# A change to a kernel

A Trainium2 kernel in Tile for eight cores. Each change is traced through the code before it is run; then its result is given, and at the end why.

## The inputs

From the reference program:

~~~python
D_MODEL = 1024
BATCH = 1
SEQ = 256
DEPTH = 2
CTX_LEN = 256
GRID_W = 64
EPS = 1e-6
CONV_W = D_MODEL // 4
CONV_K = 31
MLSTM_DH = 64
MLSTM_W = D_MODEL // 4
MLSTM_HEADS = MLSTM_W // MLSTM_DH
MLSTM_CHUNK = 64
DIFF_DH = 64
DIFF_DV = 2 * DIFF_DH
DIFF_W = D_MODEL // 2
DIFF_HEADS = DIFF_W // DIFF_DV
MIX_W = CONV_W + MLSTM_W + DIFF_W
Q_BLOCK = 128
ROPE_BASE = 10000.0
AXIS_ROT = DIFF_DH // 2
IN_SIZES = (2 * CONV_W, MLSTM_W, MLSTM_W, MLSTM_W, MLSTM_W, 4 * MLSTM_HEADS, 2 * DIFF_HEADS * DIFF_DH, 2 * DIFF_HEADS * DIFF_DH, DIFF_W)
IN_W = sum(IN_SIZES)
PEER_HEADS = 8
PEER_DK = 128
N_KEYS = 128
N_EXPERTS = N_KEYS * N_KEYS
PEER_TOPK = 16
TOKEN_BLOCK = 128
kernel_name = "hybrid_conv_mlstm_diffattn_peer_block"
_drawn_inputs = setup_float32
def setup_float32(seed: int = 0) -> dict:
    key = jax.random.key(0)
    ks = jax.random.split(key, 24)
    f32 = jnp.float32
    def nrm(k, shape, scale):
        return jax.random.normal(k, shape, f32) * scale
    gate_offset = jnp.array([0.0, 3.0, 0.0, 3.0], f32)[None, :, None]
    return {
        "x": nrm(ks[0], (BATCH, SEQ, D_MODEL), 1.0),
        "c": nrm(ks[1], (BATCH, D_MODEL), 1.0),
        "ctx": nrm(ks[2], (BATCH, CTX_LEN, D_MODEL), 1.0),
        "c_ctx": nrm(ks[3], (D_MODEL,), 1.0),
        "ada_w": nrm(ks[4], (DEPTH, D_MODEL, 6 * D_MODEL), 0.5 * D_MODEL ** -0.5),
        "ada_b": nrm(ks[5], (DEPTH, 6 * D_MODEL), 0.02),
        "norm1_g": 1.0 + nrm(ks[6], (DEPTH, D_MODEL), 0.02),
        "norm2_g": 1.0 + nrm(ks[7], (DEPTH, D_MODEL), 0.02),
        "w_in": nrm(ks[8], (DEPTH, D_MODEL, IN_W), D_MODEL ** -0.5),
        "conv_w": nrm(ks[9], (DEPTH, CONV_K, 1, CONV_W), CONV_K ** -0.5),
        "conv_b": nrm(ks[10], (DEPTH, CONV_W), 0.02),
        "conv_ln_g": 1.0 + nrm(ks[11], (DEPTH, CONV_W), 0.02),
        "conv_ln_b": nrm(ks[12], (DEPTH, CONV_W), 0.02),
        "mlstm_gate_b": gate_offset + nrm(ks[13], (DEPTH, 4, MLSTM_HEADS), 0.5),
        "mlstm_norm_g": 1.0 + nrm(ks[14], (DEPTH, MLSTM_DH), 0.02),
        "diff_lambda": nrm(ks[15], (DEPTH, 4, DIFF_DH), 0.1),
        "diff_norm_g": 1.0 + nrm(ks[16], (DEPTH, DIFF_DV), 0.02),
        "w_out": nrm(ks[17], (DEPTH, MIX_W, D_MODEL), MIX_W ** -0.5),
        "peer_wq": nrm(ks[18], (DEPTH, D_MODEL, PEER_HEADS * PEER_DK), D_MODEL ** -0.5),
        "peer_keys": nrm(ks[19], (DEPTH, PEER_HEADS, 2, N_KEYS, PEER_DK // 2), (PEER_DK // 2) ** -0.5),
        "peer_u": nrm(ks[20], (DEPTH, N_EXPERTS, D_MODEL), D_MODEL ** -0.5),
        "peer_v": nrm(ks[21], (DEPTH, N_EXPERTS, D_MODEL), PEER_HEADS ** -0.5),
        "final_g": 1.0 + nrm(ks[22], (D_MODEL,), 0.02),
    }
def setup_float32(seed=0):
    import zlib
    import numpy as np
    out = dict(_drawn_inputs(seed))
    spreads = {}
    factors = {'norm1_g': 5.138,
     'norm2_g': 4.378,
     'conv_b': 7.519,
     'conv_ln_g': 8.0,
     'conv_ln_b': 8.0,
     'mlstm_norm_g': 8.0,
     'diff_lambda': 8.0,
     'diff_norm_g': 7.298,
     'final_g': 2.828}
    for name, (base, spread) in spreads.items():
        noise = np.random.default_rng([zlib.crc32(name.encode()), seed]).standard_normal(out[name].shape)
        drawn = base * np.exp(spread * noise) if base else spread * noise
        out[name] = jnp.asarray(drawn.astype(out[name].dtype))
    for name, factor in factors.items():
        out[name] = (out[name] * factor).astype(out[name].dtype)
    return out
def setup_inputs():
    return {k: jnp.asarray(v).astype(jnp.bfloat16) for k, v in setup_float32(0).items()}
~~~

## The kernel

This version passes the check below. Parts that the changes do not touch are left out, as marked.

~~~python
import math
import numpy as np
import ml_dtypes
from concourse import mybir
import concourse.bass as bass
from concourse.kernels.custom_comms.mesh import (
    tile_mesh_allgather_device,
    tile_mesh_alltoall_device,
)
A = mybir.AluOpType
AF = mybir.ActivationFunctionType
AX = mybir.AxisListType
f32 = mybir.dt.float32
bf = mybir.dt.bfloat16
f16 = mybir.dt.float16
# ... lines 16 to 31 left out
def host_consts():
    c = {}
    fl = np.zeros((8, 128, 40), np.float32)
# ... lines 35 to 37 left out
    for r in range(8):
        h, s = r // 2, r % 2
        ff, fb = float(s == 0), float(s == 1)
        fl[r, :, 0] = ff
        fl[r, :, 1] = fb
        fl[r, :, 2] = (p // 32 == r % 4)
        fl[r, :, 3] = (p // 64 == h % 2)
        fl[r, :, 4] = -ff / 32
        fl[r, :, 5] = -fb / 32
        fl[r, :, 6 + 2 * s * 4 + h] = 1.0
        fl[r, :, 22 + (2 * s + 1) * 4 + h] = 1.0
        em[r] = (p[:, None] % 32 == p[None, :] % 32) * (p[None, :] // 32 == r % 4)
        for j in range(2):
            src = 128 * j + p[:, None]
            t = np.arange(256)[None, :]
            ok = (src <= t) if s == 0 else (src >= t)
            mk[r, :, j, :] = np.where(ok, 0.0, -1e30)
    c["fl"] = fl
# ... lines 56 to 72 left out
    for a0, na, nb in CAND:
        for a in range(a0, a0 + na):
            for b in range(nb):
# ... lines 76 to 79 left out
    pk = np.concatenate([c["fl"], rep8(c["rope"]), rep8(c["swp"]), w(rep8(c["code"])), w(c["em"]), w(c["mk"])], -1)
# ... lines 81 to 88 left out
def _kernel(tc, ins, outs):
    nc = tc.nc
    V, S, T, G = nc.vector, nc.scalar, nc.tensor, nc.gpsimd
    hc = host_consts()
    con = {k: nc.inline_tensor(v, name="cst_" + k) for k, v in hc.items()}
    ld = nc.sync.dma_start
    with tc.sbuf_pool(name="cp", bufs=1) as C, tc.sbuf_pool(name="wp", bufs=1) as W, \
# ... lines 96 to 99 left out
        def pu(dt=f32, w=512):
            return PS.tile([128, w], dt, name="pu", tag="pu", bufs=2)
        def fr(dt=f32, w=512):
            return F.tile([128, w], dt, name="fr", tag="fr")
        def fh(dt=f32, w=256):
            return F.tile([128, w], dt, name="fh", tag="fh", bufs=14)
        def sm(w, dt=f32):
            nb = w * (4 if dt in (f32, i32) else 2)
            return M.tile([128, w], dt, name="sm%d" % nb, tag="sm%d" % nb)
        def wt(shape, dt, name, tag, bufs=None):
            return W.tile(shape, dt, name=name, tag=tag, **({"bufs": bufs} if bufs else {}))
# ... lines 111 to 129 left out
        def a2a(src):
            send([src], rearrange="R P S F -> S P R F")
        modT = [None, None]
        def mod_begin(l):
            modT[l] = C.tile([128, 48, 2], f32, name="modT%d" % l)
# ... lines 135 to 137 left out
        crow = C.tile([16, 128], bf, name="crow")
        nc.scalar.dma_start(out=crow[0:8, :], in_=ins["c_ctx"][:].rearrange("(k p) -> k p", p=128))
        nc.scalar.dma_start(out=crow[8:16, :], in_=ins["c"][:, :].rearrange("o (k p) -> (o k) p", p=128))
        cwr = C.tile([32, 2, 32], bf, name="cwr")
        G.memset(cwr[:], 0.0)
        ident = C.tile([128, 128], bf, name="ident")
        nc.scalar.dma_start(out=ident[:], in_=con["id"][:, :])
        xin = M.tile([64, 1024], bf, name="xin", tag="ust", bufs=3)
        ada = {}
        gb = C.tile([128, 32], bf, name="gb")
        dl = C.tile([128, 512], bf, name="dl")
        def load_ada(l, q, gate=None):
            t = wt([128, 4, 768], bf, "ada", "GR", 2)
# ... lines 151 to 153 left out
            ld(out=t[:], in_=ins["ada_w"][l, 512 * q:512 * q + 512, :].rearrange("(k p) c -> p k c", p=128))
        load_ada(0, 0)
        ld(out=xin[0:32, :], in_=ins["ctx"][0, :, :])
        ld(out=xin[32:64, :], in_=ins["x"][0, :, :])
        load_ada(0, 1)
        pid = nc.sync.partition_id()
        rows = C.tile([98, 128], bf, name="rows")
        G.memset(rows[:], 0.0)
        zer1 = C.tile([128, 1], f32, name="zer1")
        G.memset(zer1[:], 0.0)
        eps = C.tile([128, 1], f32, name="eps")
        G.memset(eps[:], 1e-6)
        onesb = C.tile([128, 128], bf, name="onesb")
        G.memset(onesb[:], 1.0 / 128)
        one1 = C.tile([128, 1], f32, name="one1")
        G.memset(one1[:], 1.0)
        RO = {}
        pos = [0]
        def addrows(key, ap2d, eng=G):
# ... lines 173 to 178 left out
        abr = C.tile([12, 128], bf, name="abr")
        G.dma_start(out=abr[:], in_=ins["ada_b"][:, :].rearrange("l (k p) -> (l k) p", p=128))
# ... lines 181 to 186 left out
        G.dma_start(out=rows[64:66, 0:32], in_=ins["conv_b"][:, :])
        RO["cb"] = 64
        G.dma_start(out=rows[96:98, 0:64], in_=ins["mlstm_norm_g"][:, :])
        RO["mng"] = 96
        wins = [None, None]
        NWC = 560
        head = pid // 2
        def load_win(l):
            w = slot9([128, 8, NWC], bf, "win", ("W0", "B2b")[l])
            wi = ins["w_in"]
            def part(c0, start, n, reps=1, step=0):
                if reps == 1:
                    src = wi[l, :, bass.ds(start, n) if not isinstance(start, int) else slice(start, start + n)]
                    ld(out=w[:, :, c0:c0 + n], in_=src.rearrange("(k p) c -> p k c", p=128))
# ... lines 201 to 207 stand in the diff
            wins[l] = w
            def rest(gate=None):
                if gate is not None:
                    gate(w[0:1, 0, 320:321])
                part(320, head * 128 + 2576, 128)
                part(448, pid * 32, 32, 2, 256)
                part(512, pid * 32 + 1280, 32)
            return rest
        flt = C.tile([128, 40], f32, name="flt")
        fl = flt[:]
        ld(out=flt[:], in_=con["pk"][bass.ds(pid, 1), :, 0:40].rearrange("o p k -> (o p) k"))
        win_rest = load_win(0)
        wifs = [None, None]
        def make_wif(l):
            tg = fh()
            tv = tg[:, 0:256].rearrange("p (k q c) -> p k q c", q=2, c=16)
            for q in range(2):
                V.tensor_tensor(tv[:, :, q], wins[l][:, :, 544:560],
                                bc(fl[:, 6 + 16 * q:22 + 16 * q].unsqueeze(1), [128, 8, 16]), A.mult)
            ws = sm(16)
            V.tensor_reduce(ws[:].rearrange("p (k q) -> p k q", q=2), tv, AX.X, A.add)
            wif = wt([128, 8, 128], bf, "wif", "wif")
            G.tensor_copy(wif[:].rearrange("p k (q c) -> p k q c", q=2),
                          bc(ws[:].rearrange("p (k q) -> p k q", q=2).unsqueeze(3), [128, 8, 2, 64]))
            wifs[l] = wif
        pkt = C.tile([128, 1054], f32, name="pkt")
        rope = pkt[:, 40:552].rearrange("p (z t) -> p z t", z=2)
        swp = pkt[:, 552:680]
        code = pkt[:, 680:734].bitcast(i32)
        em = pkt[:, 734:798].bitcast(bf)
        mkt = pkt[:, 798:1054].bitcast(bf).rearrange("p (j t) -> p j t", j=2)
        def after(ap):
            return lambda dst: G.tensor_copy(dst, ap)
        keyr = [None, None]
        def load_keys(l, gate=None):
            keyr[l] = wt([128, 8, 2, 64], bf, "keyr", "keyr")
            if gate is not None:
                gate(keyr[l][0:1, 0, 0, 0:1])
            for p_ in range(2):
                ld(out=keyr[l][:, :, p_, :], in_=ins["peer_keys"][l, :, p_, :, :].rearrange("h n d -> n h d"))
        wo = [None, None]
        wq = {}
        def load_wo(l, gate=None):
            a = wt([128, 4, 1024], bf, "woa", "B2a")[:]
            if l == 0:
                b = slot9([128, 4, 1024], bf, "wob", "B2b")
            else:
                b = wt([128, 4, 1024], bf, "wob", "X2")[:]
# ... lines 256 to 258 left out
            for q in range(4):
                ld(out=wo[l][q // 2][:, 2 * (q % 2):2 * (q % 2) + 2, :],
                   in_=ins["w_out"][l, 256 * q:256 * q + 256, :].rearrange("(k p) c -> p k c", p=128))
        def load_wq(l, gate=None):
            for q in range(2):
                t = wt([128, 4, 1024], bf, "wq", WQ_TAG[l][q])
                if gate is not None and q == 0:
                    gate(t[0:1, 0, 0:1])
                for z in range(2):
                    r0 = 512 * q + 256 * z
                    ld(out=t[:, 2 * z:2 * z + 2, :],
# ... lines 270 to 275 left out
        def load_v(l, q, gate=None):
            t = wt([128, 16, 256], bf, "Vw", V_TAG[l][q])
            if gate is not None:
                gate(t[0:1, 0, 0:1])
            for z in range(2):
                ld(out=t[:, 8 * z:8 * z + 8, :],
# ... lines 282 to 288 left out
        def u_load(l, upto):
            while uld[l] < min(upto, 16):
                i = uld[l]
                st = M.tile([128, 1024], bf, name="ust", tag="ust", bufs=3)
                ld(out=st[:], in_=ins["peer_u"][l, 128 * i:128 * i + 128, :])
                ust[l, i] = st[:]
                uld[l] += 1
        def u_load4(l, tag, gate=None):
            i = uld[l]
            ublk.update(range(i, i + 4))
            st = wt([128, 4, 1024], bf, "ustx", tag)
            if gate is not None:
                gate(st[0:1, 0, 0:1])
            for z in range(2):
                r0 = 128 * i + 256 * z
                ld(out=st[:, 2 * z:2 * z + 2, :],
# ... lines 305 to 308 left out
        def u_fill(l, n, engs="VS"):
            for _ in range(n):
# ... lines 311 to 313 left out
                if UT[l] is None:
                    UT[l] = wt([128, 8, 2048], bf, "UT", "UT")
                u_load(l, i + 1)
                unext[l] += 1
                pt = pu(bf, 1024)
                for k in range(8):
                    T.transpose(pt[:, 128 * k:128 * k + 128], ust[l, i][:, 128 * k:128 * k + 128], ident[:])
                dst = UT[l][:, :, 128 * i:128 * i + 128]
                src = pt[:].rearrange("p (k j) -> p k j", k=8)
                if engs[i % len(engs)] == "V":
                    V.tensor_copy(dst, src)
                else:
                    S.activation(dst, src, AF.Copy)
                if i not in ublk:
                    u_load(l, uld[l] + 1)
        cp_ = pu(bf, 1024)
        T.transpose(cp_[:, 0:16], crow[:], ident[0:16, 0:16])
        cT = C.tile([128, 16], f32, name="cT")
        V.tensor_copy(cT[:], cp_[:, 0:16])
        abT = C.tile([128, 12], f32, name="abT")
        sg = C.tile([128, 16], f32, name="sg")
        S.activation(sg[:], cT[:], AF.Exp, scale=-1.0)
        V.tensor_scalar(sg[:], sg[:], 1.0, None, A.add)
        V.reciprocal(sg[:], sg[:])
        V.tensor_tensor(sg[:], sg[:], cT[:], A.mult)
        s4 = C.tile([128, 4, 8], f16, name="s4")
        sgv = sg[:].rearrange("p (v k) -> p v k", v=2)
        V.tensor_copy(s4[:, 0:2, :], sgv)
        V.tensor_tensor(s4[:, 2:4, :], sgv, s4[:, 0:2, :], A.subtract)
        xT = C.tile([128, 2, 8, 32], f32, name="xT")
        xp = pu(bf, 1024)
        for k in range(8):
            T.transpose(xp[:, 64 * k:64 * k + 64], xin[:, 128 * k:128 * k + 128], ident[0:64, 0:64])
        V.tensor_copy(xT[:].rearrange("p h k u -> p k h u"), xp[:, 0:512].rearrange("p (k h u) -> p k h u", k=8, h=2))
        ion = C.tile([128, 128], i32, name="ion")
        G.iota(ion[:], pattern=[[1, 128]], base=0, channel_multiplier=0)
        ix = C.tile([128, 128, 8], f16, name="ix")
        G.tensor_copy(ix[:], bc(ion[:].unsqueeze(2), [128, 128, 8]))
        bd = C.tile([128, 128], bf, name="bd")
        G.memset(bd[:], 0.0)
        G.memset(bd[0:64, 0:64], 1.0 / 64)
# ... lines 355 to 364 stand in the diff
        G.tensor_copy(id16[:], ident[:])
        vec = C.tile([128, 98], f32, name="vec")
        def vcol(key, l, n):
            return vec[:, RO[key] + l * n:RO[key] + (l + 1) * n]
        def rsq(out, in_, scale, n):
            t = sm(n)
            S.activation(t[:], in_, AF.Ln, scale=scale, bias=eps[:])
            S.activation(out, t[:], AF.Exp, scale=-0.5)
        def pstat(xv, nh, eng="S"):
            NT = 32 * nh
            sq = fr(bf, 1024)
# ... lines 376 to 380 left out
            pss = pu()
# ... lines 382 to 390 left out
        modc = [C.tile([128, 6, 2], f32, name="mod%d" % l) for l in range(2)]
        def mod_mm(l):
            pm = pu()
            for ct in range(6):
                for k in range(8):
                    T.matmul(pm[:, 4 * ct:4 * ct + 4], lhsT=ada[l, k // 4][:, k % 4, 128 * ct:128 * ct + 128],
                             rhs=s4[:, :, k], start=(k == 0), stop=(k == 7))
            mod = modc[l]
            pv = pm[:, 0:24].rearrange("p (c v) -> p c v", v=4)
            V.tensor_tensor(mod[:], pv[:, :, 0:2], bc(abT[:, 6 * l:6 * l + 6].unsqueeze(2), [128, 6, 2]), A.add)
            V.tensor_tensor(mod[:], pv[:, :, 2:4], mod[:], A.add)
            gather([mod[:].rearrange("p c v -> p (c v)")])
        def warm(n):
            b = pu()
            for _ in range(n):
                T.matmul(b[:].rearrange("p (a b) -> p a b", b=8), lhsT=id16[:], rhs=ix[:, 0:64, :], start=True, stop=True)
        def mchunk(l, m):
            return modT[l][:, 8 * m:8 * m + 8, :].rearrange("p k v -> p v k")
        A1 = [None, None]
        A2 = [None, None]
        def make_A(l, which=(0, 1)):
            for q, (nm, lst, m) in enumerate((("n1", A1, 1), ("n2", A2, 4))):
                if q not in which:
                    continue
                t = C.tile([128, 2, 8], f32, name="A_%s%d" % (nm, l))
                V.scalar_tensor_tensor(t[:], mchunk(l, m), 1.0, bc(vcol(nm, l, 8).unsqueeze(1), [128, 2, 8]),
# ... lines 417 to 431 stand in the diff
        V.tensor_copy(rows[64:66, 32:128].rearrange("p (g c) -> p g c", g=3), bc(rows[64:66, 0:32].unsqueeze(1), [2, 3, 32]))
        V.tensor_copy(rows[96:98, 64:128], rows[96:98, 0:64])
        vp = pu(bf, 1024)
        T.transpose(vp[:, 0:98], rows[:], ident[0:98, 0:98])
        V.tensor_copy(vec[:], vp[:, 0:98])
        warm(10)
        hTt = {}
        for hf in range(2):
            hTt[0, hf] = wt([128, 8, 2, 8, 32], f16, "hT", H_TAG[0][hf])
        begin([hTt[0, hf][:, :, a].rearrange("p r k u -> p r (k u)") for hf in range(2) for a in range(2)])
        CW = [None, None]
        cbm = C.tile([128, 2], f32, name="cbm")
        def make_conv():
            cw4 = sm(256, bf)
            pc = pu()
            for l in range(2):
                G.tensor_copy(cw4[0:32, 128 * l:128 * l + 128].rearrange("p (g c) -> p g c", g=4),
                              bc(cwr[:, l, :].unsqueeze(1), [32, 4, 32]))
                T.matmul(pc[:, 32 * l:32 * l + 32], lhsT=cw4[0:32, 128 * l:128 * l + 128], rhs=ident[0:32, 0:32],
                         start=True, stop=True)
            wsel = sm(16)
            for g in range(4):
                V.tensor_copy(wsel[32 * g:32 * g + 32, :].rearrange("p (l j) -> p l j", l=2),
                              pc[32 * g:32 * g + 32, 0:64].rearrange("p (l j g) -> p l j g", l=2, g=4)[:, :, :, g])
            for l in range(2):
                CW[l] = wt([128, 8, 128], bf, "CW", "CW%d" % l)
                V.tensor_tensor(CW[l][:], bc(em.unsqueeze(1), [128, 8, 128]),
                                bc(wsel[:, 8 * l:8 * l + 8].unsqueeze(2), [128, 8, 128]), A.mult)
        gsel = C.tile([128, 4, 16], f32, name="gsel")
        ifb = C.tile([128, 4], f32, name="ifb")
        nlam = C.tile([128, 2], f32, name="nlam")
        gd = C.tile([128, 2], f32, name="gd")
        def make_ifb():
            V.tensor_scalar(cbm[:], vec[:, RO["cb"]:RO["cb"] + 2], fl[:, 2:3], None, A.mult)
            for l in range(2):
                for q in range(2):
                    V.tensor_tensor(gsel[:, 2 * l + q, :], gb[:, 16 * l:16 * l + 16],
                                    fl[:, 6 + 16 * q:22 + 16 * q], A.mult)
            V.tensor_reduce(ifb[:], gsel[:], AX.X, A.add)
        def make_small():
            lpr = fh()
# ... lines 473 to 475 left out
            V.tensor_reduce(lsum[:], lpr[:].rearrange("p (a d) -> p a d", a=4), AX.X, A.add)
            lex = sm(4)
            S.activation(lex[:], lsum[:], AF.Exp)
            for l in range(2):
                li = 0.8 - 0.6 * math.exp(-0.3 * l)
                V.tensor_tensor(nlam[:, l:l + 1], lex[:, 2 * l + 1:2 * l + 2], lex[:, 2 * l:2 * l + 1], A.subtract)
                V.tensor_scalar(nlam[:, l:l + 1], nlam[:, l:l + 1], -li, None, A.add)
                V.tensor_scalar(gd[:, l:l + 1], vcol("dng", l, 1), 1.0 - li, None, A.mult)
        KT = [None, None]
        def make_keys(l):
            KT[l] = wt([128, 8, 128], bf, "KT", "KT")
            kp = pu(bf, 1024)
            for h in range(8):
                T.transpose(kp[:, 128 * h:128 * h + 128], keyr[l][:, h, :, :].rearrange("p a d -> p (a d)"), ident[:])
            S.activation(KT[l][:], kp[:].rearrange("p (h n) -> p h n", h=8), AF.Copy)
        def mod_hl(xnv, nh, h0, Am, shc, hi, lo):
            for h in range(nh):
                V.tensor_tensor(xnv[:, h], xnv[:, h], bc(Am[:, h0 + h].unsqueeze(2), [128, 8, 32]), A.mult)
                V.tensor_tensor(xnv[:, h], xnv[:, h], bc(shc[:, h0 + h].unsqueeze(2), [128, 8, 32]), A.add)
                S.activation(hi[:, h], xnv[:, h], AF.Copy)
                V.tensor_tensor(lo[:, h], xnv[:, h], hi[:, h], A.subtract)
        def modnorm(xv, nh, h0, Am, shc, hi, lo):
            xa = fr()
            xav = xa[:, 0:256 * nh].rearrange("p (h k u) -> p h k u", k=8, u=32)
            sq = fr(bf, 1024)
# ... lines 501 to 505 left out
            pss = pu()
# ... lines 507 to 515 left out
            for h in range(nh):
                V.tensor_tensor(xav[:, h], xav[:, h], bc(rv[:, h].unsqueeze(1), [128, 8, 32]), A.mult)
                V.tensor_tensor(xav[:, h], xav[:, h], bc(shc[:, h0 + h].unsqueeze(2), [128, 8, 32]), A.add)
                S.activation(hi[:, h], xav[:, h], AF.Copy)
            for h in range(nh):
                V.tensor_tensor(lo[:, h], xav[:, h], hi[:, h], A.subtract)
        hs0 = wt([128, 2, 2, 8, 32], f16, "hs", "GS", 2)
        make_A(0, (0,))
        mod_hl(xnv, 2, 0, A1[0], mchunk(0, 0), hs0[:, 0], hs0[:, 1])
        gather([hs0[:, a, hf].rearrange("p k u -> p (k u)") for hf in range(2) for a in range(2)])
        win_rest(after(hs0[0:1, 1, 1, 7, 31:32]))
# ... lines 527 to 535 stand in the diff
        def go(f, s, *a):
            k = f.__name__, s if isinstance(s, int) else (s.l, s.hf), str([v for v in a if isinstance(v, (int, tuple))])
            if k not in running:
                running[k] = f(s, *a)
            next(running[k], None)
        ACT_TAG = {(0, 0): "W0", (0, 1): "B2a", (1, 1): "B2b"}
        hvt, srt, h2Tt, shared = {}, {}, {}, {}
        vd = wt([128, 4, 128], f16, "dvS", "dvS")
        def half(l, hf):
            s = Half()
            s.l, s.hf, s.q = l, hf, l == 0 or hf == 1
            s.c0 = 256 * hf
            s.hT = hTt[l, hf]
            return s
        def hv_begin(s):
            if s.l not in hvt:
                hvt[s.l] = wt([128, 2, 8, 8, 32], f16, "hv", "X3")[:] if s.l == 0 else \
                    slot9([128, 2, 8, 8, 32], f16, "hv", "W0")
            s.hv = hvt[s.l][:, s.hf]
            G.tensor_copy(s.hv, s.hT[:, :, 0].rearrange("p r k u -> p k r u"))
        def snd_tile(s):
            if s.l not in srt:
                srt[s.l] = wt([128, 4, 8, 4, 32], f16, "sr", "GS", 2)
# ... lines 559 to 568 left out
        def p_if(s):
            s.w = wins[s.l]
            s.pIF = ps()[:, 0:256]
            proj(s, s.pIF, lambda k: wifs[s.l][:, k, :], [0, 1], True, True)
        def p_qk(s):
            s.pQK = ps()[:, 0:256]
            proj(s, s.pQK, lambda k: s.w[:, k, 0:128], [0, 1], True, True)
        def p_m(s):
            b = ps()
            s.pM, s.pA = b[:, 0:256], b[0:96, 256:512]
# ... lines 579 to 585 stand in the diff
            bf_ = ifb[64:128, 2 * l + 1:2 * l + 2]
            ab = fh()[0:64, :]
            S.activation(ab, s.pIF[64:128, :], AF.Abs, bias=bf_)
            S.activation(ab, ab, AF.Exp, scale=-1.0)
            S.activation(ab, ab, AF.Ln, bias=one1[0:64, :])
            yield
            s.lf = fh()[0:64, :]
            V.tensor_scalar(s.lf, s.pIF[64:128, :], bf_, 0.0, A.add, A.min)
            V.tensor_tensor(s.lf, s.lf, ab, A.subtract)
# ... lines 595 to 601 stand in the diff
                S.activation(kT[:, 0:256], s.pQK[64:128, :], AF.Copy)
            else:
                s.qk = fh()
                S.activation(s.qk[:], s.pQK, AF.Copy)
        def m_rope(s):
            s.pSw = pSw = pu()
            T.matmul(pSw[:, 0:256], lhsT=swp, rhs=s.qk[:], start=True, stop=True)
            yield
            ra, rb = fh(), fh()
            V.tensor_tensor(ra[:], s.qk[:], rope[:, 0, :], A.mult)
            V.tensor_tensor(rb[:], pSw[:, 0:256], rope[:, 1, :], A.mult)
# ... lines 613 to 621 stand in the diff
            def init(i):
                return 0.0 if hf == 0 else carry[:, i:i + 1]
            def keep(i, ap):
                if hf == 0:
                    S.activation(carry[:, i:i + 1], ap, AF.Copy)
            on = bc(one1[0:64, :], [64, 256])
            ze = bc(zer1[0:64, :], [64, 256])
            V.tensor_tensor_scan(Bf, on, lf, init(0), A.mult, A.add)
            yield
            S.mul(Bf, Bf, fl[0:64, 0:1])
            keep(0, Bf[:, 255:256])
            yield
            V.tensor_tensor_scan(Bb[:, ::-1], on, lf[:, ::-1], init(1), A.mult, A.add)
            s.scan = Bf, Bb, nf, nb, ze, init, keep
        def m_scanb(s):
            l, c0 = s.l, s.c0
            Bf, Bb, nf, nb, ze, init, keep = s.scan
            Bn = fh()[0:64, :]
            V.scalar_tensor_tensor(Bn, Bb, fl[0:64, 1:2], Bf, A.mult, A.add)
            yield
# ... lines 642 to 648 stand in the diff
            c0 = s.c0
            Bn, c_, nf, nb, ze, init, keep = s.scan
            V.tensor_tensor_scan(nf, c_, ze, init(2), A.max, A.max)
            yield
            V.tensor_tensor_scan(nb[:, ::-1], c_[:, ::-1], ze, init(3), A.max, A.max)
            keep(2, nf[:, 255:256])
            keep(3, nb[:, 0:1])
            yield
# ... lines 657 to 666 stand in the diff
            s.nk = 256 * (s.hf + 1)
            if s.hf == 0:
                b = ps()
                s.pS = [b[:, 0:256], b[:, 256:512]]
            else:
                s.pS = [ps()[:], ps()[:]]
            for i in range(2):
                T.matmul(s.pS[i][:, 0:s.nk], lhsT=s.qT[:, 128 * i:128 * i + 128], rhs=kT[:, 0:s.nk],
                         start=True, stop=True)
                if i == 0:
                    yield
        def m_soft(s):
# ... lines 679 to 685 left out
            for i in range(2):
                if i:
                    yield
                s.pr[i] = fh(f16, 512)
                S.activation(s.pr[i][:, 0:s.nk], s.pS[i][:, 0:s.nk], AF.Exp, scale=0.125, bias=s.mx[i][:, 1:2],
# ... lines 691 to 706 left out
        def m_val2(s):
            pV = s.pV
            pv = pV[:, 0:384].rearrange("p (i c) -> p i c", i=2)
            S.activation(vS[:, 2 * s.hf:2 * s.hf + 2, 0:64], pv[:, :, 0:64], AF.Copy)
            S.activation(vd[:, 2 * s.hf:2 * s.hf + 2, :], pv[:, :, 64:192], AF.Copy)
        def m_conv_in(s):
            proj(s, s.pA, lambda k: s.w[:, k, 448:544], [0], True, True)
        def m_conv_in2(s):
            sgm = fh()
            S.activation(sgm[0:32, :], s.pA[32:64, :], AF.Exp, scale=-1.0)
            S.activation(sgm[0:32, :], sgm[0:32, :], AF.Ln, bias=one1[0:32, :])
            S.activation(sgm[0:32, :], sgm[0:32, :], AF.Exp, scale=-1.0)
            yield
            u16 = fh(f16, 512)
            s.oS = wt([128, 256], f16, "oS", "oS%d" % s.hf)
            V.tensor_tensor(u16[0:32, 0:256], s.pA[0:32, :], sgm[0:32, :], A.mult)
            yield
            S.activation(s.oS[64:96, :], s.pA[64:96, :], AF.Copy)
            yield
            for g in range(4):
                dst = UB[32 * g:32 * g + 32, s.hf, 15 - g:271 - g]
                if g % 2 == 0:
                    S.activation(dst, u16[0:32, 0:256], AF.Copy)
                else:
                    V.tensor_copy(dst, u16[0:32, 0:256])
        def m_emt(s):
            pm4 = pu()
            for i in range(2):
                T.matmul(pm4[:, i:i + 1], lhsT=s.mt[32:33, 128 * i:128 * i + 128], rhs=one1[32:33, :],
# ... lines 736 to 738 left out
            S.activation(s.emt[:, 0:2], pm4[:, 0:2], AF.Exp, scale=-1.0)
        def m_weight(s, j0):
            if j0 == 0:
                s.mP = wt([128, 4 if s.hf else 2, 256], f16, "mP", "mP%d" % s.hf)
            pD, pSm = ps(), ps()
            inseg = s.hf == 0 or j0 == 2
            t = slice(s.c0, s.c0 + 256)
            for z in range(2):
                j = j0 + z
                o = pD[:, 256 * z:256 * z + 256]
# ... lines 749 to 755 stand in the diff
            yield
            V.tensor_tensor(s.mP[:, j0:j0 + 2, :].rearrange("p j t -> p (j t)"), pSm[:], dj[:], A.mult)
        def m_trans(s):
            s.PT = wt([128, 2 * (s.hf + 1), 256], f16, "PT", "PT%d" % s.hf)
            for i in range(2):
                pt = pu(f16, 1024)
                for kt in range(s.nk // 128):
                    T.transpose(pt[:, 128 * kt:128 * kt + 128], s.pr[i][:, 128 * kt:128 * kt + 128], id16[:])
                yield
                src = pt[:, 0:s.nk].rearrange("p (k q) -> p k q", q=128)
                dst = s.PT[:, :, 128 * i:128 * i + 128]
                if i % 2 == 0:
                    V.tensor_copy(dst, src)
                    yield
                else:
                    S.activation(dst, src, AF.Copy)
# ... lines 772 to 775 left out
        def m_conv(s):
# ... lines 777 to 783 left out
            pOg = pu()
            T.matmul(pOg[:, 0:256], lhsT=em[64:96, :], rhs=s.oS[64:96, :], start=True, stop=True)
            yield
            S.activation(slot(s, 2), pview(pOg[:, 0:256]), AF.Copy)
        def m_out(s):
# ... lines 789 to 805 left out
            h2m = fh(f16, 512)
# ... lines 807 to 810 left out
            S.activation(slot(s, 3), pview(pO), AF.Copy)
            s.h2v = h2v
        def m_out2(s):
            h2v = s.h2v
            ph = pu(f16, 1024)
# ... lines 816 to 818 left out
            V.tensor_scalar(slot(s, 0), pview(ph[:, 0:256]), fl[:, 3:4], None, A.mult)
            a2a(s.snd.rearrange("p s a t -> p s (a t)"))
        NT = 32
        def t_stat(s):
# ... lines 823 to 829 left out
            s.od = od = fh()
            odv = od[:, 0:4 * NT].rearrange("p (h t) -> p h t", h=4)
            rv = s.rcv.rearrange("p (h s) a t -> p h s a t", s=2)
            V.scalar_tensor_tensor(odv, rv[:, :, 1, 3, :], nlam[:, l:l + 1], rv[:, :, 0, 3, :], A.mult, A.add)
            yield
            sq = fh(bf, 512)
            V.tensor_tensor(sq[:, 2 * NT:6 * NT], od[:, 0:4 * NT], od[:, 0:4 * NT], A.mult)
            yhi = sq[:, 6 * NT:8 * NT].rearrange("p (q t) -> p q t", q=2)
            S.activation(yhi, s.yc, AF.Copy)
            S.activation(sq[:, 0:2 * NT].rearrange("p (q t) -> p q t", q=2), s.hsm, AF.Square)
            V.tensor_tensor(sq[:, 8 * NT:10 * NT].rearrange("p (q t) -> p q t", q=2), s.yc, yhi, A.subtract)
# ... lines 841 to 850 left out
            s.z = z = fh()
            zv = z[:, 0:2 * NT].rearrange("p (q t) -> p q t", q=2)
            V.tensor_tensor(zv, s.yc, bc(mu[:].unsqueeze(1), [128, 2, NT]), A.subtract)
# ... lines 854 to 859 left out
        def t_mix(s):
            l, pst, od, z = s.l, s.pst, s.od, s.z
            rs = fh()
            zv = z[:, 0:2 * NT].rearrange("p (q t) -> p q t", q=2)
            s.mix = mix = wt([128, 8, NT], f16, "mix", "mix", 2)
            ez = fh()
            S.activation(ez[:, 2 * NT:4 * NT].rearrange("p (q t) -> p q t", q=2), s.og, AF.Exp, scale=-1.0)
            S.activation(rs[:, 0:6 * NT], pst[:, 0:6 * NT], AF.Ln, bias=eps[:])
            S.activation(rs[:, 0:6 * NT], rs[:, 0:6 * NT], AF.Exp, scale=-0.5)
            S.activation(rs[:, 6 * NT:7 * NT], pst[:, 7 * NT:8 * NT], AF.Ln, scale=0.5, bias=eps[:])
            S.activation(rs[:, 6 * NT:7 * NT], rs[:, 6 * NT:7 * NT], AF.Exp, scale=-0.5)
# ... lines 871 to 874 left out
            for q in range(2):
                V.tensor_scalar(zv[:, q, :], zv[:, q, :], vcol("clg", l, 2)[:, q:q + 1], vcol("clb", l, 2)[:, q:q + 1],
                                A.mult, A.add)
            yield
            S.activation(ez[:, 0:2 * NT], z[:, 0:2 * NT], AF.Exp, scale=-1.0)
            S.activation(ez[:, 0:4 * NT], ez[:, 0:4 * NT], AF.Ln, bias=one1[:])
            S.activation(ez[:, 0:4 * NT], ez[:, 0:4 * NT], AF.Exp, scale=-1.0)
            yield
            hr = fh()
# ... lines 884 to 888 left out
        def resid(s, pd, m, n0=0, n1=8):
            l, h = s.l, s.hf
            tmp = fh()
            tv = tmp[:, 0:32 * (n1 - n0)].rearrange("p (k u) -> p k u", u=32)
            V.tensor_tensor(tv, pd, bc(mchunk(l, m)[:, h, n0:n1].unsqueeze(2), [128, n1 - n0, 32]), A.mult)
            V.tensor_tensor(xT[:, h, n0:n1], xT[:, h, n0:n1], tv, A.add)
        def t_out(s):
            l, mix = s.l, s.mix
            py = ps()
            for ks in ((4, 5, 6, 7), (2, 3), (0, 1)):
                if ks[0] != 4:
                    yield
                for d in range(8):
                    for k in ks:
# ... lines 903 to 907 left out
        def h2_begin(s):
            if s.l == 0:
                if 0 not in h2Tt:
                    h2Tt[0] = wt([128, 2, 8, 8, 32], f16, "h2T", "X3")[:]
                s.h2T = h2Tt[0][:, s.hf]
            else:
                s.h2T = slot9([128, 8, 8, 32], f16, "h2T", "W0")
            begin([s.h2T.rearrange("p r k u -> p r (k u)")])
        def h2_send(s):
            s.h2 = wt([128, 2, 1, 8, 32], f16, "h2", "h2", 2)
# ... lines 918 to 920 left out
        def gr_begin(s):
            s.GR = wt([128, 8, 16, 32], f16, "GRt", "GR", 2)
            begin([s.GR[:].rearrange("p r i u -> p r (i u)")])
        def e_begin(s):
            t = ACT_TAG[s.l, s.hf]
            s.act = wt([128, 16, 256], f16, "act", t)[:] if t == "B2a" else slot9([128, 16, 256], f16, "act", t)
            s.uh, s.gl = 0, 0
        def H(s, n, eng="S"):
            for _ in range(n):
# ... lines 930 to 938 left out
                if eng == "S":
                    S.activation(s.act[:, i, :], pH[:, 0:256], AF.Copy)
# ... lines 941 to 946 left out
        def e_q(s):
# ... lines 948 to 957 left out
            q32 = fh()
            qv = q32[:].rearrange("p (h u) -> p h u", u=32)
            S.activation(qv, pqv[:, :, 1, :], AF.Copy)
            V.tensor_tensor(qv, pqv[:, :, 0, :], qv, A.add)
            yield
            s.qh = qh = fh(f16, 512)
            S.activation(qh[:, 0:256], q32[:], AF.Copy)
            yield
            V.tensor_tensor(qh[:, 256:512], q32[:], qh[:, 0:256], A.subtract)
# ... lines 967 to 986 left out
        def e_top(s):
# ... lines 988 to 991 left out
            for z in range(2):
                en = fh()
# ... lines 994 to 1005 left out
            s.itx = itx = [fh(f16, 512) for _ in range(2)]
            itv = iti[:].rearrange("p (h a k) -> p h a k", a=2, k=16)
            for a in range(2):
                S.activation(itx[a][:].rearrange("p (j h k) -> p j h k", h=HG, k=16),
                             bc(itv[:, :, a, :].rearrange("p h j -> p j h").unsqueeze(3), [128, 16, HG, 16]), AF.Copy)
        def e_cand(s):
            stv = s.stv
            cand = fh()
            cv = cand[:, 0:HG * NCAND].rearrange("p (h c) -> p h c", c=NCAND)
            c0_ = 0
            for a0, na, nbb in CAND:
                o = cv[:, :, c0_:c0_ + na * nbb].rearrange("p h (a b) -> p h a b", b=nbb)
                V.tensor_tensor(o, bc(stv[:, :, 0, a0:a0 + na].unsqueeze(3), [128, HG, na, nbb]),
                                bc(stv[:, :, 1, 0:nbb].unsqueeze(2), [128, HG, na, nbb]), A.add)
# ... lines 1020 to 1026 left out
            s.X3 = X3 = M.tile([128, 3, HK], f16, name="X3", tag="X3", bufs=2)
            s.gx = gx = sm(HK)
            s.gxv = gxv = gx[:].rearrange("p (h k) -> p h k", k=16)
            V.tensor_tensor(gxv, bv, bc(bv[:, :, 0:1], [128, HG, 16]), A.subtract)
# ... lines 1031 to 1036 left out
            abf = sm(HG * 32, f16)
# ... lines 1038 to 1040 left out
            V.tensor_reduce(gs[:, 0:HG], gxv, AX.X, A.add)
# ... lines 1042 to 1044 left out
            for a in range(2):
                yield
                eq = fh(f16, 512)
# ... lines 1048 to 1052 left out
                while nn >= HK:
                    o = X3[:, a, :] if nn == HK else eq[:, 0:nn]
                    V.tensor_tensor(o, eq[:, 0:nn], eq[:, nn:2 * nn], A.add)
                    nn //= 2
        def e_sel(s):
            _tap("X3%d%d" % (s.l, s.hf), s.X3[:])
            pid3 = pu()
# ... lines 1060 to 1064 left out
            s.K3 = M.tile([128, 3, NT], f16, name="K3", tag="K3", bufs=2)
# ... lines 1066 to 1072 left out
        def g_chunk(s, c4):
            if c4 == 0:
                s.AB = {}
                s.GS = wt([128, 128, 32], f16, "GSt", "GS", 2)
            tb = 8 * c4
            Ae = fr(f16, 1024)
            Be = fr(f16, 1024)
# ... lines 1080 to 1088 left out
        def g_mm(s, c4):
            Av, Bv = s.AB[c4]
            for b2 in range(2):
# ... lines 1092 to 1098 left out
                S.activation(s.GS[:, :, tt:tt + 4].rearrange("p i t -> p t i"),
                             pg[:].rearrange("p (t i) -> p t i", t=4), AF.Copy)
        def g_send(s):
            a2a(s.GS[:].rearrange("p (s i) u -> p s (i u)", s=8))
        def pr_begin(q0, q1):
            PR = wt([128, 8, 2 * (q1 - q0), 32], f16, "PR", "GR", 2)
            begin([PR[:].rearrange("p r d t -> p r (d t)")])
            return PR
        def out_piece(s, qs):
            nd = 2 * len(qs)
            q0 = min(qs)
            PO = wt([128, 8, nd, 32], f16, "PO", "GS", 2)
            for q in qs:
                for d in range(2):
# ... lines 1113 to 1119 left out
                    src = pd[:, 0:256].rearrange("p (s u) -> p s u", u=32)
                    if d % 2 == 0:
                        V.tensor_copy(dst, src)
                    else:
                        S.activation(dst, src, AF.Copy)
# ... lines 1125 to 1135 left out
        def next_begin(hf):
            t = wt([128, 8, 2, 8, 32], f16, "hT", H_TAG[1][0] if hf == 0 else "X1")
            hTt[1, hf] = t
            begin([t[:, :, a].rearrange("p r k u -> p r (k u)") for a in range(2)])
        def next_h(hf):
            hs = wt([128, 2, 1, 8, 32], f16, "hs1", "h2", 2)
            yield from modnorm(xT[:, hf:hf + 1], 1, hf, A1[1], mchunk(1, 0), hs[:, 0], hs[:, 1])
            gather([hs[:, a, 0].rearrange("p k u -> p (k u)") for a in range(2)])
        id32 = C.tile([128, 128], f32, name="id32")
        def make_id32():
            G.tensor_copy(id32[:], ident[:])
        fin = {}
        def fin_part(k0, k1):
            if not fin:
                fin["pt"] = [ps(), ps()]
                fin["ss"] = pu()
                fin["n"] = 0
            sq = fh(bf, 512)
            sqv = sq[:, 0:256].rearrange("p (k t) -> p k t", k=8)[:, k0:k1]
            S.activation(sqv, xT[:, 1, k0:k1], AF.Square)
            xg = fh()
# ... lines 1157 to 1167 left out
        def fin_send():
            rs = sm(4)
            S.activation(rs[0:32, 1:2], fin["ss"][0:32, 0:1], AF.Ln, scale=0.125, bias=eps[0:32, :])
            S.activation(rs[0:32, 0:1], rs[0:32, 1:2], AF.Exp, scale=-0.5)
            om = M.tile([32, 1024], bf, name="om", tag="ust", bufs=3)
            S.activation(om[:, 0:512], fin["pt"][0][0:32, :], AF.Copy, scale=rs[0:32, 0:1])
            V.tensor_scalar(om[:, 512:1024], fin["pt"][1][0:32, :], rs[0:32, 0:1], None, A.mult)
            gather([om[:]])
            nc.sync.dma_start(out=outs[0][0, :, :].rearrange("(r u) d -> u r d", u=32), in_=oa)
        x = half(0, 1)
        c = half(0, 0)
# ... lines 1179 to 1184 stand in the diff
        g_qk(c)
        go(m_scan, c)
        go(m_scan, c)
        go(m_scan, c)
        go(m_scanb, c)
        go(m_scanb, c)
        p_if(x)
# ... lines 1192 to 1200 stand in the diff
        hv_begin(x)
        u_load4(0, "X4", after(c.hT[0:1, 7, 1, 7, 31:32]))
# ... lines 1203 to 1209 stand in the diff
        go(m_soft, c)
        snd_tile(x)
        go(m_soft, c)
        go(m_rope, x)
        go(m_scan, x)
        go(m_scan, x)
        m_conv_in(c)
        go(m_softn, c)
        go(m_scan, x)
        go(m_conv_in2, c)
        p_m(x)
        go(m_scanb, x)
        go(m_scanb, x)
        go(m_conv_in2, c)
        go(m_conv_in2, c)
        go(m_trans, c)
        go(m_trans, c)
        go(m_val, c)
        go(m_soft, c)
# ... lines 1229 to 1241 stand in the diff
        go(m_weight, c, 0)
        go(m_weight, c, 0)
        snd_tile(c)
        snd_begin(c)
        go(m_emt, c)
        go(m_conv, c)
        go(m_conv, c)
        go(m_out, c)
# ... lines 1250 to 1255 stand in the diff
        go(m_trans, c)
        go(m_out, c)
        go(m_out, c)
        go(m_out, c)
        go(m_conv_in2, x)
        go(m_out, c)
        go(m_out2, c)
        go(m_out2, c)
        go(m_soft, x)
        go(m_conv_in2, x)
# ... lines 1266 to 1297 left out
        go(t_out, c)
        go(t_out, c)
        go(t_out, c)
        go(m_weight, x, 2)
        go(h2_send, c)
        go(h2_send, c)
        go(h2_send, c)
        go(m_trans, x)
        go(m_trans, x)
        go(m_conv, x)
# ... lines 1308 to 1314 stand in the diff
        go(m_softn, x)
        make_keys(0)
        go(e_q, c)
        go(m_emt, x)
        go(m_emt, x)
        go(e_q, c)
        go(e_q, c)
        go(m_weight, x, 2)
        go(m_weight, x, 2)
        go(m_trans, x)
# ... lines 1325 to 1457 left out
        make_A(1)
# ... lines 1459 to 1519 left out
        c1 = half(1, 0)
# ... lines 1521 to 1543 left out
        hv_begin(c1)
# ... lines 1545 to 1548 left out
        x1 = half(1, 1)
# ... lines 1550 to 1556 left out
        p_if(c1)
# ... lines 1558 to 1560 left out
        p_m(c1)
# ... lines 1562 to 1564 left out
        go(m_val, c1)
        p_qk(c1)
        go(m_val, c1)
        go(g_if, c1)
        go(g_if, c1)
        g_qk(c1)
        p_if(x1)
        go(m_scan, c1)
        hv_begin(x1)
        go(m_scan, c1)
        go(m_scan, c1)
# ... lines 1576 to 1587 stand in the diff
        go(m_scan, x1)
        go(m_val, x1)
        go(m_scan, x1)
        u_load4(1, "X5")
        go(m_scanb, x1)
        go(m_scanb, x1)
# ... lines 1594 to 1602 stand in the diff
        u_fill(1, 1, "V")
        u_fill(1, 1, "S")
        m_conv_in(x1)
        go(m_scan2, c1)
        go(m_conv_in2, x1)
        go(m_conv_in2, x1)
        go(m_conv_in2, x1)
        go(m_scores, x1)
        go(m_scores, x1)
        go(m_val, x1)
# ... lines 1613 to 1770 left out
        oa = wt([32, 8, 2048], bf, "oa", "UT")[:, :, 0:1024]
# ... lines 1772 to 1777 left out
~~~

## The check

Each version is built for the chip and then run in the instruction-level simulator with its race detector on. The run must end, and the outputs must be finite and agree with the reference within bounds. A version can fail by a data race, a semaphore race, a deadlock, NaN or inf, wrong values, a read of memory that it has not written, or a refusal by the build. The simulator fills memory that was never written with NaN and refuses most reads of bytes that still belong to an earlier tile. Tile gives a tile its slot at its first write; tiles of one tag take their slots in the order in which the code first writes them, while other ready work may be reordered; a deadlock over slots is found when the kernel is built. The race detector takes semaphore waits and drains, with what follows from them, as order. Queue order serves between TensorE's matmuls and transposes, except in the row-tile case below; on another engine it does not order a compute instruction's write after an earlier compute instruction's read, whatever the distance. It also counts as data races, when nothing orders them, two engines on one PSUM bank and 32-partition quadrant, reads included; two matmuls from different row tiles of one tiling mode into one bank and quadrant; and two Pool instructions in which different Q7 cores both read or both write the same 16 partitions, the cores being counted from each operand's start partition. A wait on an engine's compute instruction covers its earlier compute instructions. Most reads of SBUF or PSUM bytes last written under another tensor's name are refused, padding included.

## Change 1, to the kernel above

~~~diff
--- before.py
+++ after.py
@@ -201,7 +201,8 @@
                 else:
                     src = wi[l, :, bass.ds(start, reps * step)].rearrange("(k p) (z c) -> p k z c", p=128, z=reps)
                     for z in range(reps):
-                        ld(out=w[:, :, c0 + n * z:c0 + n * z + n], in_=src[:, :, z, 0:n])
+                        y = (1, 0, 2)[z] if reps == 3 else z
+                        ld(out=w[:, :, c0 + n * y:c0 + n * y + n], in_=src[:, :, z, 0:n])
             part(544, 1536, 16)
             part(0, pid * 64 + 1552, 64, 2, 512)
             part(128, head * 64 + 512, 64, 3, 256)
@@ -355,10 +356,10 @@
         G.memset(bd[64:128, 64:128], 1.0 / 64)
         UB = C.tile([128, 2, 284], f16, name="UB")
         G.memset(UB[:], 0.0)
-        w1 = C.tile([64, 512], f32, name="w1")
-        G.memset(w1[32:64, :], 1.0)
-        w2 = C.tile([64, 512], f32, name="w2")
-        G.memset(w2[0:32, :], 1.0 / 32)
+        w1 = C.tile([128, 512], f16, name="w1")
+        G.memset(w1[:], 1.0)
+        w2 = C.tile([128, 512], f16, name="w2")
+        G.memset(w2[:], 1.0)
         vS = C.tile([128, 4, 65], f16, name="vS")
         G.memset(vS[:], 1.0)
         id16 = C.tile([128, 128], f16, name="id16")
@@ -417,15 +418,15 @@
                                        A.add, A.mult)
                 lst[l] = t
         rs0 = pstat(xT[:], 2, "V")
+        ap_ = pu(bf, 1024)
+        T.transpose(ap_[:, 0:12], abr[:], ident[0:12, 0:12])
+        V.tensor_copy(abT[:], ap_[:, 0:12])
+        mod_mm(0)
         make_wif(0)
         xn = fr()
         xnv = xn[:].rearrange("p (h k u) -> p h k u", k=8, u=32)
         for h in range(2):
             V.tensor_tensor(xnv[:, h], xT[:, h], rep_k(rs0, 2)[h], A.mult)
-        ap_ = pu(bf, 1024)
-        T.transpose(ap_[:, 0:12], abr[:], ident[0:12, 0:12])
-        V.tensor_copy(abT[:], ap_[:, 0:12])
-        mod_mm(0)
         gate = after(modc[0][0:1, 0, 0:1])
         gate(pkt[0:1, 0:1])
         ld(out=pkt[:], in_=con["pk"][bass.ds(pid, 1), :, :].rearrange("o p k -> (o p) k"))
@@ -527,9 +528,6 @@
         ld(out=dl[:], in_=ins["diff_lambda"][:, :, :].rearrange("l g h -> (l g h)").partition_broadcast(128))
         u_load(0, 3)
         _tap("hs0", hs0[:])
-        make_A(0, (1,))
-        make_ifb()
-        make_conv()
         class Half:
             pass
         running = {}
@@ -579,7 +577,7 @@
             proj(s, s.pM, lambda k: s.w[:, k, 128:256], [0, 1], True, True)
         kk = wt([128, 512], f32, "kk", "kk")
         kT = kk[0:64, :]
-        mkT = kk[64:128, :]
+        ks = wt([128, 512], f16, "ks", "ks")
         carry = C.tile([64, 4], f32, name="carry")
         def g_if(s):
             l, c0, hf = s.l, s.c0, s.hf
@@ -595,7 +593,7 @@
         def g_qk(s):
             if s.q:
                 qq = fh()
-                s.qT, s.mqT = qq[0:64, :], qq[64:128, :]
+                s.qT = qq[0:64, :]
             if s.hf == 0:
                 if s.q:
                     S.activation(s.qT, s.pQK[0:64, :], AF.Copy)
@@ -613,9 +611,18 @@
             V.tensor_tensor(s.qT, ra[0:64, :], rb[0:64, :], A.add)
             V.tensor_tensor(kT[:, 256:512], ra[64:128, :], rb[64:128, :], A.add)
         def m_copy(s):
+            t = slice(s.c0, s.c0 + 256)
+            S.activation(ks[0:64, t], s.pM[0:64, :], AF.Copy, scale=0.125)
             if s.q:
-                S.activation(s.mqT, s.pM[0:64, :], AF.Copy)
-            S.activation(mkT[:, s.c0:s.c0 + 256], s.pM[64:128, :], AF.Copy, scale=0.125)
+                q2 = fh(f16, 512)
+                s.q2, s.ql = q2[:, 0:256], q2[0:64, 256:512]
+                S.activation(s.q2[64:128, :], s.pM[64:128, :], AF.Copy)
+            yield
+            V.scalar_tensor_tensor(ks[64:128, t], s.pM[0:64, :], 0.125, ks[0:64, t], A.mult, A.subtract)
+            if s.q:
+                yield
+                V.tensor_tensor(s.ql, s.pM[64:128, :], s.q2[64:128, :], A.subtract)
+                S.activation(s.q2[0:64, :], s.pM[64:128, :], AF.Copy)
         def m_scan(s):
             l, c0, hf, lf = s.l, s.c0, s.hf, s.lf
             Bf, Bb, nf, nb = [fh()[0:64, :] for _ in range(4)]
@@ -642,7 +649,9 @@
             c_ = fh()[0:64, :]
             V.scalar_tensor_tensor(c_, s.pIF[0:64, :], ifb[0:64, 2 * l:2 * l + 1], Bn, A.add, A.subtract)
             yield
-            S.activation(w1[0:32, c0:c0 + 256], c_[0:32, :], AF.Copy)
+            S.activation(w1[0:32, c0:c0 + 256], c_[0:32, :], AF.Copy, scale=1.0 / 32)
+            yield
+            V.scalar_tensor_tensor(w1[64:96, c0:c0 + 256], c_[0:32, :], 1.0 / 32, w1[0:32, c0:c0 + 256], A.mult, A.subtract)
             keep(1, Bb[:, 0:1])
             s.scan = Bn, c_, nf, nb, ze, init, keep
         def m_scan2(s):
@@ -657,10 +666,15 @@
             if s.q:
                 nfs = fh()
                 S.mul(nfs[32:64, :], nf[32:64, :], fl[32:64, 4:5])
-                V.scalar_tensor_tensor(w2[32:64, c0:c0 + 256], nb[32:64, :], fl[32:64, 5:6], nfs[32:64, :], A.mult, A.add)
+                t = slice(c0, c0 + 256)
+                wm = fh()
+                V.scalar_tensor_tensor(wm[32:64, :], nb[32:64, :], fl[32:64, 5:6], nfs[32:64, :], A.mult, A.add)
                 yield
+                S.activation(w2[32:64, t], wm[32:64, :], AF.Copy)
                 s.mt = fh()
-                V.scalar_tensor_tensor(s.mt[32:64, :], w2[32:64, c0:c0 + 256], -32.0, Bn[32:64, :], A.mult, A.add)
+                V.scalar_tensor_tensor(s.mt[32:64, :], wm[32:64, :], -32.0, Bn[32:64, :], A.mult, A.add)
+                yield
+                V.tensor_tensor(w2[96:128, t], wm[32:64, :], w2[32:64, t], A.subtract)
         def m_scores(s):
             s.mx, s.pr, s.pS = {}, {}, {}
             s.mxt = M.tile([128, 8], f32, name="mxt", tag="mxt%d" % s.hf, bufs=1)
@@ -749,7 +763,9 @@
                 T.matmul(o, lhsT=w1[:, 128 * j:128 * j + 128], rhs=w2[:, t], start=True, stop=not inseg)
                 if inseg:
                     T.matmul(o, lhsT=ident[:], rhs=mkt[:, z, :], start=False, stop=True)
-                T.matmul(pSm[:, 256 * z:256 * z + 256], lhsT=mkT[:, 128 * j:128 * j + 128], rhs=s.mqT, start=True, stop=True)
+                o = pSm[:, 256 * z:256 * z + 256]
+                T.matmul(o, lhsT=ks[:, 128 * j:128 * j + 128], rhs=s.q2, start=True, stop=False)
+                T.matmul(o, lhsT=ks[0:64, 128 * j:128 * j + 128], rhs=s.ql, start=False, stop=True)
             yield
             dj = fr()
             S.activation(dj[:], pD[:], AF.Exp)
@@ -1179,6 +1195,9 @@
         load_wo(0)
         p_if(c)
         p_qk(c)
+        make_A(0, (1,))
+        make_ifb()
+        make_conv()
         go(g_if, c)
         go(g_if, c)
         hv_begin(c)
@@ -1192,9 +1211,12 @@
         p_qk(x)
         make_small()
         go(m_scanb, c)
+        go(m_scanb, c)
         go(m_scan2, c)
         go(m_scan2, c)
         p_m(c)
+        go(m_scan2, c)
+        go(m_scan2, c)
         go(m_scan2, c)
         go(g_if, x)
         go(g_if, x)
@@ -1203,7 +1225,9 @@
         go(m_scores, c)
         go(m_scores, c)
         g_qk(x)
-        m_copy(c)
+        go(m_copy, c)
+        go(m_copy, c)
+        go(m_copy, c)
         u_load4(0, "X5")
         u_fill(0, 1, "S")
         go(m_soft, c)
@@ -1229,13 +1253,15 @@
         go(m_softn, c)
         go(m_val, c)
         go(m_scanb, x)
+        go(m_scanb, x)
         go(m_scan2, x)
         go(m_trans, c)
         go(m_rope, x)
         go(m_weight, c, 0)
-        m_copy(x)
+        go(m_copy, x)
+        go(m_copy, x)
+        go(m_copy, x)
         go(m_conv_in2, c)
-        go(m_scan2, c)
         go(m_emt, c)
         go(m_scan2, x)
         m_val2(c)
@@ -1250,6 +1276,8 @@
         go(m_conv, c)
         load_ada(1, 1)
         m_conv_in(x)
+        go(m_scan2, x)
+        go(m_scan2, x)
         go(m_scan2, x)
         go(m_scores, x)
         go(m_conv, c)
@@ -1308,7 +1336,6 @@
         h2_begin(c)
         go(h2_send, c)
         go(m_conv, x)
-        go(m_scan2, x)
         mod_begin(1)
         mod_mm(1)
         go(m_soft, x)
@@ -1576,12 +1603,14 @@
         go(m_scanb, c1)
         go(m_scanb, c1)
         go(m_scanb, c1)
+        go(m_scanb, c1)
         go(m_scan2, c1)
         go(m_scan2, c1)
         go(g_if, x1)
         p_qk(x1)
         g_qk(x1)
-        m_copy(c1)
+        go(m_copy, c1)
+        go(m_copy, c1)
         go(g_if, x1)
         go(m_scan, x1)
         m_val2(c1)
@@ -1594,9 +1623,13 @@
         go(m_rope, x1)
         go(m_rope, x1)
         go(m_scanb, x1)
+        go(m_scanb, x1)
         go(m_scan2, x1)
         p_m(x1)
-        m_copy(x1)
+        go(m_copy, x1)
+        go(m_copy, x1)
+        go(m_copy, x1)
+        go(m_scan2, x1)
         go(m_scan2, x1)
         go(m_scan2, x1)
         go(m_scan2, x1)
~~~

### Trace

1. Hunks in order.
- `load_win`: for `reps == 3`, destination slots are permuted by `(1, 0, 2)`.
- `w1`, `w2`: from `[64, 512]` f32 to `[128, 512]` f16, memset fully to 1.0.
- `ap_`/`abT`/`mod_mm(0)` move ahead of `make_wif(0)` and `xn` (tag `pu`).
- `make_A(0, (1,))`, `make_ifb()`, `make_conv()` move to after `p_qk(c)`.
- `mkT` goes; `ks` `[128, 512]` f16 arrives under tag `ks`. `g_qk` loses `mqT`.
- `m_copy` becomes a generator with a new `fh` tile `q2`.
- `m_scanb` gains a yield and a write to `w1[64:96]`.
- `m_scan2` gains `wm`, a yield and a write to `w2[96:128]`.
- `m_weight`: two f16 matmuls per `z` into `pSm`.
- The schedule: extra `go` calls, with two `m_scan2` calls displaced.

2. Column permutation. Only `part(128, head * 64 + 512, 64, 3, 256)` has three repeats; the others shown have two or one. z=0 (start 512) now lands at 192:256, z=1 (768) at 128:192, z=2 (1024) at 256:320. `p_m` projects `s.w[:, k, 128:256]`, so `s.pM[0:64]` holds the second block and `s.pM[64:128]` the first. Previously rows 0:64 were `mqT` and rows 64:128, scaled by 0.125, were `mkT`. The new `m_copy` scales `pM[0:64]` by 0.125 and treats `pM[64:128]` as the query. The roles agree. Block 2 stays in place, so the value projection is not disturbed.

3. Algebra of `pSm`. `ks[0:64]` is k_hi and `ks[64:128]` is 0.125·k − k_hi. `q2[64:128]` is q_hi and `q2[0:64]` is q_hi too, both rounded from the same PSUM rows. The K=128 matmul gives k_hi·q_hi + k_lo·q_hi. The second, `ks[0:64]` against `s.ql`, adds k_hi·q_lo. Only the lo·lo product is missing, about 2^-22 relative. Are all read bytes written? `q2[:, 0:256]` is covered by two S writes, and `ql` by the V write on rows 0:64. Columns 256:512 of rows 64:128 stay unwritten, and nothing printed reads them.

4. Algebra of `pD`. Rows 0:32 give c_hi/32 × 1, rows 32:64 give 1 × wm_hi, rows 64:96 give c_lo/32 × 1, rows 96:128 give 1 × wm_lo. `wif` repeats one column 64 times, so the 32 rows are equal and the sum is c + 32·wm, as before with 1/32 in `w2`. The constant rows come from the full memsets. Could f16 overflow? c is an input gate less a cumulative log gate over at most 512 positions; divided by 32 it is tens, far below 65504. The residual error after multiplying by 32 is near 1e-4 in an exponent, which is small. `s.mt` uses `wm * -32 + Bn` in f32, the earlier expression.

5. Operand legality. `w1[64:96]` reads SBUF at start 0 twice; `w2[96:128]` reads SBUF at start 32 twice. Both pairs share a quadrant, which is what the Trainium skill's VectorE page asks for. `ks[64:128]` and `s.ql` each take one PSUM and one SBUF tensor, within that page's partner rule of at most one PSUM tensor input. No engine writes f16 into PSUM here. Output quadrants differ from input quadrants, but starts are 0, 32, 64 or 96.

6. PSUM accumulation. For z=0 in `pSm`: start, then the 64-row accumulate, then z=1 start. The z=1 start clears the bank's bits only after the z=0 group is finished in queue order, so no partial is lost. Is a row-tile race possible? The 64-row matmul sits at row 0 and the others use all 128 rows; those are different modes sharing rows 0–63, and no second 64-row tile writes the bank. `pD` is now 128 rows in both `w1` and `ident` matmuls. S and V both read `pM` in `m_copy`; Tile serialises two engines on one bank of a tensor.

7. Step counts. `m_scanb` has three yields, so four goes are needed to publish `Bn, c_`.
- c: two, then two more after `make_small()`: four, ahead of `m_scan2`.
- x: two, then two: four, ahead of its first `m_scan2`.
- c1: three plus one. x1: two plus two.

`m_scan2` has four yields when `s.q`, so five goes.
- c: two, `p_m`, three: five, before `m_weight(c, 0)` and `m_emt(c)`.
- x: one, one after `m_emt(c)`, three after `m_conv_in(x)`: five. The removed late call is covered.
- x1: one before `p_m(x1)`, four after the copies: five.
- c1 has `s.q` false, so it ends after two yields; three goes suffice.

`m_copy`: two yields with `s.q`, three goes for c, x, x1; one yield without, two goes for c1. All match. The c copies finish before the first `m_weight(c, 0)`, and `keep(1, ...)` of c runs before x's third `m_scan`.

8. Moved blocks. `ifb` is first read in `g_if`, which follows the new place. `em` comes from `pkt`, loaded earlier. `CW`, `cbm` and `A2` serve `m_conv` and `h2_send`, later. For `mod_mm(0)`, `abT` is written directly before. `pu` has two slots: `ap_` dies at the `abT` copy, so `pm` can take a slot even if `rs0` still held `pss`; `pstat`'s ending is left out, but neither case needs three at once. The gate copy reads `modc[0]` after its write.

9. Slots of `fh`, 14 of them: does `q2` cause a deadlock? `qq` of c now dies at `m_scores(c)`, where it used to live until `m_weight`, and `q2` of c begins after. At the second `m_rope(x)` the live set is `mt`, `q2`, `pr[0]`, `pr[1]` of c, `qk`, `Bn`, `c_`, `nf` of x, `u16`, `ra`, `rb`, `qq`: twelve. After it, `qk`, `ra`, `rb` and `q2` of c die and `q2` of x arrives: nine. At x's late `m_scan2`, `Bn`, `nf`, `nb`, `qq`, `q2`, `nfs`, `wm` make seven beside temporaries of `m_out`, partly unseen. `nfs` goes with that step, `nf` and `nb` too. No sum printed exceeds 14.

10. Space: `w1` and `w2` each shrink from 2048 to 1024 bytes per partition and `ks` adds 1024, a net saving of 1024.

11. Forecast. No failure follows from the printed lines. The riskiest new access is the full 128-row read of `ks` and `s.q2` in `m_weight`; it is closed by `S.activation(s.q2[0:64, :], s.pM[64:128, :], AF.Copy)` in the third `go(m_copy, ...)`. Residual doubt lies in `fh` pressure in the unseen bodies. The version is expected to pass.

Verdict before the run: it passes the check (chance of passing: 85 in 100).

### Result

The version passed the check.

## Why change 1 passed

A near version produced NaN or inf:

~~~text
concourse.bass_interp.WorkerFailure: Worker process crashed during simulation: 1 (exit code 1), 2 (exit code 1), 3 (exit code 1), 4 (exit code 1), 5 (exit code 1), 6 (exit code 1), 7 (exit code 1), 8 (exit code 1)
Worker 1 raised bass_rust.NonfiniteError: dt.float32@ps_651_set:[[512, 128], [1, 512]]_acted has 23886 nonfinite elements, 36.4471435546875%
(The other workers' errors are in this exception's `raised`, and on stderr.)
~~~

From that version to this one:

~~~diff
--- before.py
+++ after.py
@@ -1195,8 +1195,8 @@
         load_wo(0)
         p_if(c)
+        p_qk(c)
         make_A(0, (1,))
         make_ifb()
         make_conv()
-        p_qk(c)
         go(g_if, c)
         go(g_if, c)
@@ -1216,4 +1216,6 @@
         go(m_scan2, c)
         p_m(c)
+        go(m_scan2, c)
+        go(m_scan2, c)
         go(m_scan2, c)
         go(g_if, x)
@@ -1261,6 +1263,4 @@
         go(m_copy, x)
         go(m_conv_in2, c)
-        go(m_scan2, c)
-        go(m_scan2, c)
         go(m_emt, c)
         go(m_scan2, x)
@@ -1277,4 +1277,6 @@
         load_ada(1, 1)
         m_conv_in(x)
+        go(m_scan2, x)
+        go(m_scan2, x)
         go(m_scan2, x)
         go(m_scores, x)
@@ -1335,6 +1337,4 @@
         go(h2_send, c)
         go(m_conv, x)
-        go(m_scan2, x)
-        go(m_scan2, x)
         mod_begin(1)
         mod_mm(1)
~~~

The easiest break is issue order inside the generators. `m_weight` reads `w2[:, t]` in its first `go`, while `m_scan2` writes `w2[32:64, t]` only in its fourth part and `w2[96:128, t]` in its fifth. In the code each `go` issues one part; Tile tracks dependencies in issue order, so a read issued before the write gets the older value. That value is the `G.memset(w2[:], 1.0)`, so neither an unwritten read nor a race would be reported.

This version issues five `go(m_scan2, c)` before `go(m_weight, c, 0)`: two, then three after `p_m(c)`.

The near version had three before it and two after, just ahead of `go(m_emt, c)`. Rows 32:64 and 96:128 were then 1 against 1, adding 32 + 32 = 64 to c where 32·wm belongs. A c above about 25 overflows an f32 `Exp`. The message fits: 23886 is 36.447% of 65536 = 128 × 512, a whole `ps` tile read by an activation, likely `S.activation(dj[:], pD[:], AF.Exp)`. It does not name the half. The x calls had the same defect: the last two stood after `go(m_weight, x, 2)`. The diff also moves `p_qk(c)`, which changes no value that `m_weight` reads.

The kernel before the change was protected because its single `w2[32:64, ...]` write was in part three, and three calls preceded `m_weight`.

On a chip. No chip run of this version is shown, and a pass in the simulator leaves that open.

The trace in hindsight. Step 7 decided it: five calls counted and placed "before `m_weight(c, 0)`". False: step 5, "that page's partner rule of at most one PSUM tensor input"; the rule stands on the PSUM page, not the VectorE page. The other sums recompute: four parts of `m_scanb`, twelve then nine `fh` tiles, 1024 bytes saved. Step 9's list is nevertheless long by two: `pr[0]` of c has its last printed read in the first `go(m_trans, c)` and `pr[1]` in the third, both before the second `go(m_rope, x)`, so the error is on the safe side. Step 11 ranked `ks` and `s.q2` riskiest, although the near failure lay in `w2`. Step 4's "it is tens" was a guess. Steps 8 and 9 leaned on left-out bodies (`m_conv`, `pstat`, `m_out`). The pass settles the `fh` doubt for the build.

To carry over. When a generator step gains yields, count the calls issued before each consumer as well as their total, and check which part writes each row the consumer reads; a buffer filled beforehand by a memset hides a late write.
